# Moving the first group's input RMS-norm scale from before the input projection to the evacuation of its results

A Trainium2 kernel in raw Bass, reviewed for correctness before it was run.

## The reference

~~~python
import math
import jax, jax.numpy as jnp
from jax import lax
import numpy as np
D_MODEL = 1024
BATCH = 1
SEQ = 512
DEPTH = 1
SB_HEADS = 8
SB_HEAD_DIM = 64
SB_WIDTH = SB_HEADS * SB_HEAD_DIM
SB_BLOCK = 128
GDN_HEADS = 4
GDN_HEAD_DIM = 128
GDN_WIDTH = GDN_HEADS * GDN_HEAD_DIM
GDN_CONV = 4
GDN_CHUNK = 64
D_MIX = SB_WIDTH + GDN_WIDTH
D_IN = 3 * SB_WIDTH + 4 * GDN_WIDTH + 2 * GDN_HEADS
PEER_HEADS = 8
PEER_NKEYS = 128
PEER_EXPERTS = PEER_NKEYS * PEER_NKEYS
PEER_DKEY = 256
PEER_HALF = PEER_DKEY // 2
PEER_TOPK = 16
PEER_TOKEN_BLOCK = 128
EPS = 1e-6
kernel_name = 'hybrid_stickbreak_gdn_peer'
def rms_norm(x, g):
    xf = x.astype(jnp.float32)
    y = xf * lax.rsqrt(jnp.mean(xf * xf, axis=-1, keepdims=True) + EPS)
    return (y * g.astype(jnp.float32)).astype(x.dtype)
def l2_normalize(x):
    return x * lax.rsqrt(jnp.sum(x * x, axis=-1, keepdims=True) + EPS)
def stick_breaking_attention(q, k, v):
    dtype = v.dtype
    q, k, v = (t.astype(jnp.float32) for t in (q, k, v))
    seq, head_dim = q.shape[2], q.shape[3]
    scale = head_dim ** -0.5
    outs = []
    for blk in range(seq // SB_BLOCK):
        start, end = blk * SB_BLOCK, (blk + 1) * SB_BLOCK
        z = jnp.einsum('bhqd,bhkd->bhqk', q[:, :, start:end], k[:, :, :end]) * scale
        causal = jnp.arange(end)[None, :] < (start + jnp.arange(SB_BLOCK))[:, None]
        log_keep = jnp.where(causal, jax.nn.log_sigmoid(-z), 0.0)
        rest = lax.cumsum(log_keep, axis=3, reverse=True) - log_keep
        weights = jnp.where(causal, jnp.exp(jax.nn.log_sigmoid(z) + rest), 0.0)
        outs.append(jnp.einsum('bhqk,bhkd->bhqd', weights, v[:, :, :end]))
    return jnp.concatenate(outs, axis=2).astype(dtype)
def causal_depthwise_conv(x, w):
    width, seq = w.shape[0], x.shape[1]
    xp = jnp.pad(x, ((0, 0), (width - 1, 0), (0, 0)))
    return sum(w[i] * xp[:, i:i + seq] for i in range(width))
def gated_delta_rule_chunked(q, k, v, g, beta):
    bsz, heads, seq, dk = q.shape
    dv = v.shape[-1]
    c = GDN_CHUNK
    n = seq // c
    q, k, v = (t.reshape(bsz, heads, n, c, -1) for t in (q, k, v))
    g = g.reshape(bsz, heads, n, c)
    beta = beta.reshape(bsz, heads, n, c)
    gc = lax.cumsum(g, axis=3)
    lower_incl = jnp.tril(jnp.ones((c, c), dtype=bool))
    lower_strict = jnp.tril(jnp.ones((c, c), dtype=bool), -1)
    diff = gc[..., :, None] - gc[..., None, :]
    decay_in = jnp.exp(jnp.where(lower_incl, diff, -jnp.inf))
    k_beta = k * beta[..., None]
    a_mat = jnp.where(lower_strict, jnp.einsum('bhnid,bhnjd->bhnij', k_beta, k) * decay_in, 0.0)
    eye = jnp.eye(c, dtype=q.dtype)
    t_inv = lax.linalg.triangular_solve(a_mat + eye, jnp.broadcast_to(eye, a_mat.shape),
                                        left_side=True, lower=True, unit_diagonal=True)
    u = jnp.einsum('bhnij,bhnjd->bhnid', t_inv, v * beta[..., None])
    w = jnp.einsum('bhnij,bhnjd->bhnid', t_inv, k_beta * jnp.exp(gc)[..., None])
    attn_intra = jnp.where(lower_incl, jnp.einsum('bhnid,bhnjd->bhnij', q, k) * decay_in, 0.0)
    q_dec = q * jnp.exp(gc)[..., None]
    k_dec = k * jnp.exp(gc[..., -1:] - gc)[..., None]
    chunk_decay = jnp.exp(gc[..., -1])
    def step(state, inp):
        q_c, k_c, u_c, w_c, a_c, d_c = inp
        v_new = u_c - jnp.einsum('bhcd,bhde->bhce', w_c, state)
        o_c = jnp.einsum('bhcd,bhde->bhce', q_c, state) + jnp.einsum('bhij,bhje->bhie', a_c, v_new)
        state = state * d_c[..., None, None] + jnp.einsum('bhcd,bhce->bhde', k_c, v_new)
        return state, o_c
    xs = tuple(jnp.moveaxis(t, 2, 0) for t in (q_dec, k_dec, u, w, attn_intra, chunk_decay))
    state0 = jnp.zeros((bsz, heads, dk, dv), dtype=q.dtype)
    _, o = lax.scan(step, state0, xs)
    return jnp.moveaxis(o, 0, 2).reshape(bsz, heads, seq, dv)
def gated_deltanet(qkv, z, a, b, conv_w, a_log, dt_bias, out_g):
    bsz, seq, _ = qkv.shape
    dtype = qkv.dtype
    f32 = jnp.float32
    qkv = jax.nn.silu(causal_depthwise_conv(qkv.astype(f32), conv_w.astype(f32)))
    qkv = qkv.reshape(bsz, seq, 3, GDN_HEADS, GDN_HEAD_DIM).transpose(2, 0, 3, 1, 4)
    q = l2_normalize(qkv[0]) * GDN_HEAD_DIM ** -0.5
    k = l2_normalize(qkv[1])
    v = qkv[2]
    beta = jax.nn.sigmoid(b.astype(f32)).transpose(0, 2, 1)
    g = (-jnp.exp(a_log.astype(f32)) * jax.nn.softplus(a.astype(f32) + dt_bias.astype(f32))).transpose(0, 2, 1)
    o = gated_delta_rule_chunked(q, k, v, g, beta)
    o = rms_norm(o.transpose(0, 2, 1, 3), out_g) * jax.nn.silu(
        z.astype(f32).reshape(bsz, seq, GDN_HEADS, GDN_HEAD_DIM))
    return o.reshape(bsz, seq, GDN_WIDTH).astype(dtype)
def peer_ffn(h, w_q, keys1, keys2, u_tab, v_tab):
    bsz, seq, d = h.shape
    tokens = bsz * seq
    hf = h.reshape(tokens, d)
    q = (hf @ w_q).astype(jnp.float32).reshape(tokens, PEER_HEADS, 2, PEER_HALF)
    s1 = jnp.einsum('thd,hnd->thn', q[:, :, 0], keys1.astype(jnp.float32))
    s2 = jnp.einsum('thd,hnd->thn', q[:, :, 1], keys2.astype(jnp.float32))
    v1, i1 = lax.top_k(s1, PEER_TOPK)
    v2, i2 = lax.top_k(s2, PEER_TOPK)
    cand_score = (v1[..., :, None] + v2[..., None, :]).reshape(tokens, PEER_HEADS, PEER_TOPK * PEER_TOPK)
    cand_id = (i1[..., :, None] * PEER_NKEYS + i2[..., None, :]).reshape(tokens, PEER_HEADS, PEER_TOPK * PEER_TOPK)
    top_score, pos = lax.top_k(cand_score, PEER_TOPK)
    expert_id = jnp.take_along_axis(cand_id, pos, axis=-1)
    gate = jax.nn.softmax(top_score, axis=-1)
    n_blocks = tokens // PEER_TOKEN_BLOCK
    sel = PEER_HEADS * PEER_TOPK
    xs = (hf.reshape(n_blocks, PEER_TOKEN_BLOCK, d),
          expert_id.reshape(n_blocks, PEER_TOKEN_BLOCK, sel),
          gate.reshape(n_blocks, PEER_TOKEN_BLOCK, sel))
    def block(args):
        xb, idb, gb = args
        u_sel = u_tab[idb].astype(jnp.float32)
        act = jax.nn.gelu(jnp.einsum('tkd,td->tk', u_sel, xb.astype(jnp.float32)), approximate=False)
        return jnp.einsum('tk,tkd->td', gb * act, v_tab[idb].astype(jnp.float32))
    y = lax.map(block, xs)
    return y.reshape(bsz, seq, d).astype(h.dtype)
def hybrid_layer(x, norm1_g, w_in, sb_q_norm_g, sb_k_norm_g, sb_out_norm_g, gdn_conv_w, gdn_a_log,
                 gdn_dt_bias, gdn_out_norm_g, w_out, norm2_g, peer_w_q, peer_keys1, peer_keys2,
                 peer_u, peer_v):
    bsz, seq, _ = x.shape
    h = rms_norm(x, norm1_g)
    proj = h @ w_in
    o1 = 3 * SB_WIDTH
    o2 = o1 + 3 * GDN_WIDTH
    o3 = o2 + GDN_WIDTH
    sb = proj[..., :o1].reshape(bsz, seq, 3, SB_HEADS, SB_HEAD_DIM)
    gdn_qkv = proj[..., o1:o2]
    gdn_z = proj[..., o2:o3]
    gdn_a = proj[..., o3:o3 + GDN_HEADS]
    gdn_b = proj[..., o3 + GDN_HEADS:]
    q = rms_norm(sb[:, :, 0], sb_q_norm_g).transpose(0, 2, 1, 3)
    k = rms_norm(sb[:, :, 1], sb_k_norm_g).transpose(0, 2, 1, 3)
    v = sb[:, :, 2].transpose(0, 2, 1, 3)
    sb_o = stick_breaking_attention(q, k, v).transpose(0, 2, 1, 3)
    sb_o = rms_norm(sb_o, sb_out_norm_g).reshape(bsz, seq, SB_WIDTH)
    gdn_o = gated_deltanet(gdn_qkv, gdn_z, gdn_a, gdn_b, gdn_conv_w, gdn_a_log, gdn_dt_bias, gdn_out_norm_g)
    x = x + jnp.concatenate([sb_o, gdn_o], axis=-1) @ w_out
    x = x + peer_ffn(rms_norm(x, norm2_g), peer_w_q, peer_keys1, peer_keys2, peer_u, peer_v)
    return x
def setup_inputs(seed: int = 0) -> dict:
    key = jax.random.key(seed)
    ks = jax.random.split(key, 17)
    f32 = jnp.float32
    L = DEPTH
    def nrm(k, shape, scale):
        return jax.random.normal(k, shape, f32) * scale
    def gain(k, shape):
        return 1.0 + 0.02 * jax.random.normal(k, shape, f32)
    dt = jnp.exp(jax.random.uniform(ks[8], (L, GDN_HEADS), f32, math.log(1e-3), math.log(1e-1)))
    return {
        'x': jax.random.normal(ks[0], (BATCH, SEQ, D_MODEL), f32),
        'norm1_g': gain(ks[1], (L, D_MODEL)),
        'w_in': nrm(ks[2], (L, D_MODEL, D_IN), D_MODEL ** -0.5),
        'sb_q_norm_g': gain(ks[3], (L, SB_HEAD_DIM)),
        'sb_k_norm_g': gain(ks[4], (L, SB_HEAD_DIM)),
        'sb_out_norm_g': gain(ks[5], (L, SB_HEAD_DIM)),
        'gdn_conv_w': nrm(ks[6], (L, GDN_CONV, 3 * GDN_WIDTH), GDN_CONV ** -0.5),
        'gdn_a_log': jnp.log(jax.random.uniform(ks[7], (L, GDN_HEADS), f32, 1.0, 16.0)),
        'gdn_dt_bias': dt + jnp.log(-jnp.expm1(-dt)),
        'gdn_out_norm_g': gain(ks[9], (L, GDN_HEAD_DIM)),
        'w_out': nrm(ks[10], (L, D_MIX, D_MODEL), D_MIX ** -0.5),
        'norm2_g': gain(ks[11], (L, D_MODEL)),
        'peer_w_q': nrm(ks[12], (L, D_MODEL, PEER_HEADS * PEER_DKEY), D_MODEL ** -0.5),
        'peer_keys1': nrm(ks[13], (L, PEER_HEADS, PEER_NKEYS, PEER_HALF), PEER_HALF ** -0.5),
        'peer_keys2': nrm(ks[14], (L, PEER_HEADS, PEER_NKEYS, PEER_HALF), PEER_HALF ** -0.5),
        'peer_u': nrm(ks[15], (L, PEER_EXPERTS, D_MODEL), D_MODEL ** -0.5),
        'peer_v': nrm(ks[16], (L, PEER_EXPERTS, D_MODEL), PEER_TOPK ** -0.5),
    }
def reference(x, norm1_g, w_in, sb_q_norm_g, sb_k_norm_g, sb_out_norm_g, gdn_conv_w, gdn_a_log,
              gdn_dt_bias, gdn_out_norm_g, w_out, norm2_g, peer_w_q, peer_keys1, peer_keys2,
              peer_u, peer_v):
    for layer in range(DEPTH):
        x = hybrid_layer(x, norm1_g[layer], w_in[layer], sb_q_norm_g[layer], sb_k_norm_g[layer],
                         sb_out_norm_g[layer], gdn_conv_w[layer], gdn_a_log[layer], gdn_dt_bias[layer],
                         gdn_out_norm_g[layer], w_out[layer], norm2_g[layer], peer_w_q[layer],
                         peer_keys1[layer], peer_keys2[layer], peer_u[layer], peer_v[layer])
    return x
_drawn_inputs = setup_inputs
def setup_inputs(seed=0):
    import zlib
    import numpy as np
    out = dict(_drawn_inputs(seed))
    spreads = {}
    factors = {'sb_q_norm_g': 5.552,
     'sb_k_norm_g': 6.448,
     'sb_out_norm_g': 3.399,
     'gdn_out_norm_g': 15.256,
     'norm2_g': 13.034}
    for name, (base, spread) in spreads.items():
        noise = np.random.default_rng([zlib.crc32(name.encode()), seed]).standard_normal(out[name].shape)
        drawn = base * np.exp(spread * noise) if base else spread * noise
        out[name] = __import__('jax').numpy.asarray(drawn.astype(out[name].dtype))
    for name, factor in factors.items():
        out[name] = (out[name] * factor).astype(out[name].dtype)
    return out
~~~

## The kernel before

This version passed the check below.

Parts that the change does not touch are left out, as marked.

~~~python
import math
from contextlib import ExitStack
import concourse.bass as bass
from concourse import mybir
ALU = mybir.AluOpType
ACT = mybir.ActivationFunctionType
AX = mybir.AxisListType
F32 = mybir.dt.float32
I32 = mybir.dt.int32
U32 = mybir.dt.uint32
P = 128
D = 1024
T = 512
NT = T // P
DC = D // P
SBH, SBD = 8, 64
SBW = SBH * SBD
GH, GD = 4, 128
GW = GH * GD
CONV = 4
EPS = 1e-6
COL_GQ, COL_Z = 3 * SBW, 3 * SBW + 3 * GW
COL_AB = COL_Z + GW
PH, NKEYS, HALF, TOPK = 8, 128, 128, 16
KEY_BITS = 7
NS = 2 * PH
SEL = PH * TOPK
NEG = -1.0e30
LOWEST = -3.0e38
NL = 7
KB = 256
GT = 2
NG = NT // GT
TG = GT * P
BLOCK_COL = {"gq": COL_GQ, "gk": COL_GQ + GW, "gv": COL_GQ + 2 * GW, "z": COL_Z,
             "sq": 0, "sk": SBW, "sv": 2 * SBW}
CHANNELS = ("gq", "gk", "gv")
BY_TOKENS = ("z", "sk", "sq", "sv")
DHALF = DC // 2
BLOCKS = [["gk", "gq", "gv", "z", "sk", "sq", "sv"], ["sk", "sq", "sv", "gk", "gq", "gv", "z"]]
WCOLS = 256
NBLK = 2 * len(BLOCKS[0])
NUNIT = 2 * NBLK
WRING = [3, 2]
AT_ONCE = [4, 2, 1, 1]
# ... lines 46 to 48 left out
UH = 2
UK = UH * TOPK
NQ = P // UK
LAG = UK + 4
UNITS = NT * PH // UH
ZG, ZW = 36, 32
CHOOSE_AT, CHOOSE_EVERY = SEL - 20, 14
LINKS = 13
# ... lines 57 to 67 left out
LINK_AT = link_places()
CHOICES = [(0, 0)] + sorted({choice[:2] for links in LINK_AT.values() for choice in links})
SOFT_BEFORE = 8
WEIGH_BEFORE, WEIGH_AFTER = [UK - 4, UK - 3, UK - 2], [1, 2, 3]
PAIRS = 9 * UK
QUAD = 4
QUADS = (NT * SEL - PAIRS) // QUAD
QUAD_ROWS = 9
SINGLE = NT * SEL - QUAD
LATE = NT * SEL - 8
HEAD_SOFT = 6
SOFT = {UK * (k + 1) - SOFT_BEFORE: k for k in range(PAIRS // UK)}
# ... lines 80 to 93 left out
CONSUMED = consumed()
PAIR_KB = [130 + 8 * a for a in range(9)] + [48 + 8 * a for a in range(4)] + [16 + 8 * a for a in range(4)] + [203]
# ... lines 96 to 107 left out
PAIR_AT = pair_slots()
# ... lines 109 to 126 left out
def recur(t):
    return [("nw", t, 0), ("vn", t, 0), ("os", t, 0), ("st", t, 0), ("on", t, 0)]
def stick(tiles, ahead):
    steps = [(t, i) for t in tiles for i in range(SBH // AT_ONCE[t])]
    out = []
# ... lines 132 to 136 left out
STICKS = [step[1:] for tiles in ([0, 1], [2, 3]) for step in stick(tiles, 2) if step[0] == "z"]
# ... lines 138 to 140 left out
ROUTE = [0, 1, 4, 8, 12, 16, 20, 23]
def by_tokens(t, i):
    return t > 0 or i > 1
def first_group():
    after = {0: [("ga", 0, 0)], 1: [("silu", 0, 0), ("ga", 0, 1)], 4: [("silu", 0, 3), ("sqr", 0, 0)],
             5: [("ss", 0, 0), ("silu", 0, 4), ("ga", 0, 2)], 8: [("silu", 0, 7), ("sqr", 0, 1)],
             9: [("ss", 0, 1), ("silu", 0, 8)],
             10: [("silu", 0, 9), ("qk", 0, 0), ("qk", 1, 0)], 13: [("mv", 0, 0)], 14: [("mv", 1, 0), ("mk", 0, 0)],
             15: [("mk", 1, 0)], 18: [("sn", 0, 1)], 19: [("sn", 1, 1)], 20: [("sback", 0, 1)],
             21: [("sback", 1, 1)], 22: [("sn", 0, 0)], 23: [("sn", 1, 0)], 24: [("sback", 0, 0)], 25: [("sback", 1, 0)]}
    head, late = [], []
    for u in range(NUNIT):
        at = head if u <= 5 else late
        at.append(("proj", 0, u))
        at += after[u] if u in after else [("silu", 0, u - 1)] if 1 <= u <= 12 else []
    chains = []
    for a, b in zip(inverse(0), inverse(1)):
        chains += [a, b]
    out = [("xsq", 0, 0), ("xsc", 0, 0)] + [("ht", 0, i) for i in range(DC // 2 - 1)] + [("rb", 0, 0), ("ht", 0, DC // 2 - 1)]
    out += head + spread(late, chains)
    out += [("z", 0, 0), ("z", 0, 1), ("nw", 0, 0), ("sp", 0, 0), ("r", 0, 0), ("vn", 0, 0), ("sp", 0, 1), ("r", 0, 1),
            ("o", 0, 0), ("os", 0, 0), ("o", 0, 1), ("osn", 0, 0), ("on", 0, 0), ("nw", 1, 0), ("st", 0, 0),
            ("z", 1, 0), ("z", 1, 1), ("sp", 1, 0), ("sp", 1, 1), ("mix", 0, 0), ("mix", 0, 1), ("r", 1, 0),
            ("wo", 0, 0), ("add", 0, 0), ("wo", 0, 1), ("add", 0, 1), ("n2", 0, 0), ("vn", 1, 0), ("z", 1, 2),
            ("h2T", 0, 0), ("h2T", 0, 1), ("os", 1, 0), ("sp", 1, 2), ("q1", 0, 0), ("st", 1, 0), ("s1", 0, 0), ("choose", 0, 0),
            ("r", 1, 1), ("z", 1, 3), ("sp", 1, 3), ("choose", 0, 1), ("o", 1, 0), ("o", 1, 1), ("r", 1, 2), ("q1", 0, 1),
            ("o", 1, 2), ("r", 1, 3), ("s1", 0, 1), ("o", 1, 3), ("osn", 1, 0), ("on", 1, 0)]
    out += [("q", 0, 1), ("s", 0, 1), ("mix", 1, 0), ("mix", 1, 1), ("wo", 1, 0), ("wo", 1, 1), ("add", 1, 0), ("add", 1, 1),
            ("n2", 1, 0), ("xsq", 1, 0), ("q", 0, 2)]
    return out + [("h2T", 1, 0), ("h2T", 1, 1), ("qt", 0, 2), ("q", 1, 0), ("s", 0, 2), ("qt", 1, 0), ("q", 1, 1),
                  ("s", 1, 0), ("qt", 1, 1), ("s", 1, 1)]
ON_AT = 2
HELD = {("st", 1, 0): 0, ("on", 1, 0): ON_AT, ("add", 1, 0): 9, ("add", 1, 1): 9, ("n2", 1, 0): 9}
LAST_QUERIES = {26: [("q", 0, 3)], 28: [("qt", 0, 3)], 29: [("s", 0, 3)], 33: [("q", 1, 2)], 34: [("qt", 1, 2)],
# ... lines 175 to 192 left out
SCALE_AT, BEGIN = 32, 40
DELTA = 143
LEVELS = DELTA + 8
RECUR = LEVELS + 4 * NL
MIXED = RECUR + 20
END = MIXED + 14
# ... lines 199 to 260 left out
def layer_kernel(nc, x, norm1_g, w_in, w_ab, sb_q_norm_g, sb_k_norm_g, sb_out_norm_g, gdn_conv_w, gdn_a_log,
# ... lines 262 to 267 left out
    BEFORE, AT = first_group(), places()
    ORDER = BEFORE + [step for n in sorted(AT) for step in AT[n]]
# ... lines 270 to 278 left out
    BEFORE_USES = {b: max(n for step, (bb, n) in USE.items() if bb == b) for b in range(8)}
    UNITS_DONE = [step for step in ORDER if step[0] == "proj" and unit(step[1], step[2])[0] in CHANNELS]
    NORMED = [step for step in ORDER if step[0] == "sn"]
    HALVED = [step[1:] for step in ORDER if step[0] == "proj" and unit(*step[1:])[0] in BY_TOKENS and unit(*step[1:])[1:] == (0, 1)]
    with ExitStack() as ctx:
        def sb(name, shape, dt=F32):
            return ctx.enter_context(nc.sbuf_tensor(name, shape, dt))
        def sem(name):
            return ctx.enter_context(nc.semaphore(name))
# ... lines 288 to 298 left out
        S = at(189, GH, P)
# ... lines 300 to 304 left out
        wab = at(187.5, DC, 2 * GH)
        halo = at(187.75, 3 * GH, CONV - 1)
        rs_k, rq, rq2, brs, lnrs = (at(188 + 0.0625 * i, NT, GH) for i in range(5))
        xsc, xss = at(188.375, NT), at(188.5625, NT)
        ea, nea = at(188.4375, GH), at(188.5, GH)
        hT = [at(16, DC, TG), at(138, DC, TG)]
        wbuf = [[at(24 + 8 * i, DC, WCOLS) for i in range(3)], [at(146 + 8 * i, DC, WCOLS) for i in range(2)]]
        wbuf_rows = [[at(24 + 8 * i, DHALF, 2 * WCOLS) for i in range(3)], [at(146 + 8 * i, DHALF, 2 * WCOLS) for i in range(2)]]
        junk = [[at(16, D), at(20, D)], [at(170, D), at(174, D)]]
        diag = [at(126, GT, P), at(178, GT, P)]
        raw = [[at(138, TG + CONV - 1), at(139.03125, TG + CONV - 1)], [at(134, TG + CONV - 1), at(135.03125, TG + CONV - 1)]]
        conv = [[at(140.25, TG), at(141.25, TG)], [at(182, TG), at(183, TG)]]
        gkT = [at(112, GH, TG), at(162, GH, TG)]
        gqT = [at(116, GH, TG), at(166, GH, TG)]
        gvT = [at(120, GH, TG), at(170, GH, TG)]
        ztok = [at(170, GT, GW), at(174, GT, GW)]
        stage = {"sk": [at(142.25, GT, SBW), at(174, GT, SBW)], "sq": [at(146.25, GT, SBW), at(178, GT, SBW)]}
        squares = [at(150.25, GT, SBW), at(182, GT, SBW)]
        gsq = [at(154.25, GH, TG), at(178, GH, TG)]
        sqT = [at(174, SBH // 2, TG), at(170, SBH // 2, TG)]
        ez = [[at(122, 512), at(124, 512)], [at(174, 512), at(176, 512)]]
        sp_ = [ez[0], [at(178, 512), at(180, 512)]]
        wts = [[at(126, 512), at(128, 512)], [at(182, 512), at(184, 512)]]
        behind = [at(136.25, 2 * P), at(101, 2 * P)]
        osb = [at(178, GT, SBW), at(130, GT, SBW)]
# ... lines 330 to 344 left out
        UB, VB = 8, 10
# ... lines 346 to 348 left out
        FIRST = 10
        first_row = [at(k, D) for k in (8, 12, 80, 84, 174, 122, 126, 170, 178, 182)]
        EARLY, EARLY_AT = 8, 29
# ... lines 352 to 391 left out
        psum = ctx.enter_context(nc.psum_tensor("psum", [P, 8, 512], F32))
# ... lines 393 to 417 left out
        def bank_for(kind, t, i=0, slot=0):
            return bank[USE[kind, t, i, slot][0]]
        def heads(v):
            return v.rearrange("p (h i) -> p h i", h=GH)
        def half_of(v, lv, second):
# ... lines 423 to 452 left out
        def _(sp):
            def w_block(g, b):
                block_ = BLOCK_COL[BLOCKS[g][b // 2]] // WCOLS + b % 2
                slot = b % WRING[g]
                if b >= WRING[g]:
# ... lines 458 to 460 left out
                    else:
                        sp.wait_ge(*filled("proj", g, last))
                sp.dma_start(wbuf[g][slot], w_in[block_]).then_inc(w_block_in[g][slot], 16)
            for t in range(GT):
                sp.dma_start(xs[:, t], x_d[:, t]).then_inc(x_in[t], 16)
            w_block(0, 0)
            sp.dma_start(g1c[:], norm1_g).then_inc(s["g1_in"], 16)
            sp.dma_start(wab, w_ab).then_inc(s["wab_in"], 16)
            for dst, src in pars:
                sp.dma_start(dst, src).then_inc(s["par_in"], 16)
            for b in range(1, NBLK):
                w_block(0, b)
# ... lines 473 to 478 left out
            for c in range(5):
                sp.dma_start(w_out_s[0][c], w_out_d[:, c]).then_inc(s["wout_in"], 16)
            sp.wait_ge(*filled("proj", 0, NUNIT - 1))
            sp.wait_ge(*filled("sback", 1, 0))
            for half in range(2):
                for c in range(DC):
                    sp.dma_start(w_q_h[half][c], w_q_d[:, c, half * NS // 2 * HALF:(half + 1) * NS // 2 * HALF]).then_inc(s["wq_in"], 16)
            sp.dma_start(keysT, keys_t[0].rearrange("a d n -> d a n")).then_inc(s["keys_in"], 16)
            sp.wait_ge(*filled("os", 0))
            sp.dma_start(g2b, norm2_g[0].partition_broadcast(P)).then_inc(s["g2_in"], 16)
# ... lines 489 to 512 left out
            sp.wait_ge(*filled("mix", 3, 1))
            sp.dma_start(keysT, keys_t[0].rearrange("a d n -> d a n")).then_inc(s["keys_in"], 16)
            sp.wait_ge(*filled("wo", 3, 1))
            for c in (3, 4, 5, 7):
# ... lines 517 to 528 left out
        def _(pool):
            pool.memset(ones[:], 1.0)
            pool.drain()
            def tri(dst, src, op, base, cm, step, fill):
                return pool.affine_select(out=dst, in_=src, compare_op=op, fill=fill, base=base,
                                          pattern=[[step, P]], channel_multiplier=cm)
# ... lines 535 to 644 left out
        def _(pe):
# ... lines 646 to 650 left out
            def project(g, u):
# ... lines 652 to 656 left out
                if name in BY_TOKENS:
# ... lines 658 to 663 left out
                    if part:
                        mm.then_inc(filled("proj", g, u)[0], 1)
                    elif k:
                        mm.then_inc(s["halved"], 1)
                    return
                w = wbuf[g][slot]
                for dc in range(DC):
                    if u == 0:
                        pe.wait_ge(*turned(g, dc))
                    mm = pe.matmul(ps[:, 0:TG], w[:, dc, k * P:(k + 1) * P], hT[g][:, dc], start=dc == 0, stop=dc == DC - 1)
                mm.then_inc(filled("proj", g, u)[0], 1)
            def gate_steps(g, i):
                if i == 0:
# ... lines 677 to 680 left out
                    for k in range(GT):
                        for dc in range(DC):
                            mm = pe.matmul(ps[:, k * 2 * GH:(k + 1) * 2 * GH], hT[g][:, dc, k * P:(k + 1) * P], wab[:, dc],
                                           start=dc == 0, stop=dc == DC - 1)
                    mm.then_inc(filled("ga", g, 0)[0], 1)
                elif i == 2:
                    ps = claim("ga", g, 2)
# ... lines 688 to 692 left out
                    pe.matmul(ps[:, n:2 * n], tri_gt[:], gall, start=True, stop=True)
                    pe.matmul(ps[:, 2 * n:3 * n], ones[:], gall, start=True, stop=True).then_inc(filled("ga", g, 2)[0], 1)
            def attention(kind, t, i):
                n, w = STICKS.index((t, i)), AT_ONCE[t] * P
# ... lines 697 to 727 left out
                else:
                    ps = claim("o", t, i)
                    if i == 0:
                        for u in range(unit_of(g, "sv", 1, 0), unit_of(g, "sv", 1, 1) + 1):
                            pe.wait_ge(*read("proj", g, u))
                    pe.wait_ge(*read("z", t, i))
                    for hh, h in enumerate(step_heads(t, i)):
# ... lines 735 to 738 left out
            def delta(kind, t, i):
# ... lines 740 to 776 left out
                elif kind == "y":
# ... lines 778 to 787 left out
                    for h in range(GH):
                        if i:
                            mm = pe.matmul(b[:, half_cols[h]], XW[t][:, h], half_of(TT[t][:, h], i, 1), start=True, stop=True)
                        else:
                            mm = pe.transpose(b[:, cols[h]], XW[t][:, h], ident[:])
                    mm.then_inc(filled("y", t, i, int(two))[0], 1)
                elif kind in ("mk", "mv"):
                    ps = claim(kind, t)
# ... lines 796 to 830 left out
            def step_(kind, t, i):
                if kind == "ht" and t == 0:
                    for k in range(GT):
                        for j in range(DC // 2) if i == 0 and k == 0 else [i] if k else []:
                            ps = claim("ht", 0, j)
                            for c in range(2):
                                if j == 0 and c == 0:
                                    pe.wait_ge(x_in[k], 16)
                                mm = pe.transpose(ps[:, c * TG + k * P:c * TG + (k + 1) * P], xs[:, k, (2 * j + c) * P:(2 * j + c + 1) * P], ident[:])
                    mm.then_inc(filled("ht", 0, i)[0], 1)
                elif kind == "rb":
                    ps = claim("rb", 0)
                    pe.wait_ge(s["diag_rdy"], 1)
                    pe.matmul(ps[:, 0:TG], ones[:], diag[0].rearrange("p k c -> p (k c)"), start=True, stop=True).then_inc(filled("rb", 0)[0], 1)
                elif kind == "ht":
                    ps = claim("ht", t, i)
                    pe.wait_ge(s["diag_rdy"], t + 1)
                    for k in range(GT):
                        mm = pe.matmul(ps[:, k * P:(k + 1) * P], xs[:, GT * t + k, i * P:(i + 1) * P], diag[t][:, k], start=True, stop=True)
                    mm.then_inc(filled("ht", t, i)[0], 1)
                elif kind == "proj":
                    project(t, i)
# ... lines 853 to 904 left out
                elif kind == "h2T":
                    ps = claim("h2T", t, i)
                    pe.wait_ge(s["h2_half"], 2 * t + i + 1)
                    for c in range(4):
                        mm = pe.transpose(ps[:, c * P:(c + 1) * P], h2[t][:, (4 * i + c) * P:(4 * i + c + 1) * P], ident[:])
                    mm.then_inc(filled("h2T", t, i)[0], 1)
                elif kind == "q":
                    ps = claim("q", t, i)
                    if i == 0:
                        for a in range(2):
                            pe.wait_ge(*read("h2T", t, a))
                    if i % 2 == 0:
                        pe.wait_ge(s["wq_in"], 16 * DC * (3 if t >= GT else 1 + i // 2))
# ... lines 918 to 924 left out
                            w, at_ = w_q_h[0][c], j
                            mm = pe.matmul(ps[:, j % 4 * P:(j % 4 + 1) * P], w[:, at_ * HALF:(at_ + 1) * HALF], h2T[t][:, c],
                                           start=c == 0, stop=c == DC - 1)
                    mm.then_inc(filled("q", t, i)[0], 1)
                elif kind == "q1":
                    ps = claim("q1", 0, i)
                    if i == 0:
                        for a in range(2):
                            pe.wait_ge(*read("h2T", 0, a))
                        pe.wait_ge(s["wq_in"], 16 * DC)
                    for j in range(2 * i, 2 * i + 2):
                        for c in range(DC):
                            mm = pe.matmul(ps[:, j * P:(j + 1) * P], w_q_h[0][c][:, j * HALF:(j + 1) * HALF], h2T[0][:, c],
                                           start=c == 0, stop=c == DC - 1)
                    mm.then_inc(filled("q1", 0, i)[0], 1)
                elif kind == "s1":
                    ps = claim("s1", 0, i)
                    pe.wait_ge(*read("q1", 0, i))
                    pe.wait_ge(s["keys_in"], 16)
                    for j in range(2 * i, 2 * i + 2):
                        mm = pe.matmul(ps[:, j * NKEYS:(j + 1) * NKEYS], qs[0][:, j], keysT[:, j], start=True, stop=True)
                    mm.then_inc(filled("s1", 0, i)[0], 1)
                elif kind == "qt":
                    ps = claim("qt", t, i)
                    pe.wait_ge(*read("q", t, i))
                    for j in range(4):
                        mm = pe.transpose(ps[:, j * P:(j + 1) * P], qs[t % 2][:, 4 * i + j], ident[:])
                    mm.then_inc(filled("qt", t, i)[0], 1)
                elif kind == "s":
                    ps = claim("s", t, i)
                    pe.wait_ge(*read("qt" if by_tokens(t, i) else "q", t, i))
                    pe.wait_ge(s["keys_in"], 16 * (t // GT + 1))
                    for j in range(4 * i, 4 * i + 4):
# ... lines 958 to 1025 left out
        def _(act):
            def gate_steps(g, i):
                tiles = of(g)
                if i == 1:
# ... lines 1030 to 1036 left out
                    act.drain()
                    act.activation(gt2[:, tiles], gt2[:, tiles], ACT.Ln, bias=1.0).then_inc(s["gate_act"], 1)
                elif i == 2:
                    act.wait_ge(*filled("ga", g, 2))
                    act.preload_act_table_set("natural_log_exp_and_others")
                    sums = bank_for("ga", g, 2)[:, 0:3 * GT * GH].rearrange("p (a t h) -> p a t h", a=3, t=GT)
                    act.mul(ngc[:, tiles], sums[:, 0], -1.0)
                    act.activation(egc[:, tiles], sums[:, 0], ACT.Exp)
                    act.activation(ekd[:, tiles], sums[:, 1], ACT.Exp)
                    act.activation(etot[:, tiles], sums[:, 2], ACT.Exp).then_inc(read("ga", g, 2)[0], 1)
                    act.wait_ge(s["rs_rdy"], 2 * g + 1)
                    act.activation(lnrs[:, tiles], rs_k[:, tiles], ACT.Ln).then_inc(s["gate_act"], 1)
            def projected(g, u):
                name, part, k = unit(g, u)
                if name in BY_TOKENS and not part:
                    return
                ps = bank_for("proj", g, u)[:, 0:TG if name in CHANNELS else SBW]
                act.wait_ge(*filled("proj", g, u))
                if name in CHANNELS:
                    n = UNITS_DONE.index(("proj", g, u))
                    if n >= 2:
                        act.wait_ge(s["conv_done"], n - 1)
                    ins = act.copy(raw[g][n % 2][:, CONV - 1:], ps)
                elif name == "z":
                    ins = act.activation(ztok[g][:, k], ps, ACT.Silu)
                else:
                    dst = sv[g] if name == "sv" else stage[name][g]
                    ins = act.copy(dst[:, k], ps)
                ins.then_inc(read("proj", g, u)[0], 1)
            def silu(g, u):
                name, part, k = unit(g, u)
                n = UNITS_DONE.index(("proj", g, u))
                act.wait_ge(s["conv_done"], n + 1)
                dst = {"gk": gkT, "gq": gqT, "gv": gvT}[name][g][:, 2 * part + k]
                act.activation(dst, conv[g][n % 2], ACT.Silu).then_inc(s["silu_done"], 1)
            def attention(kind, t, i):
                n, g = STICKS.index((t, i)), t // GT
# ... lines 1074 to 1098 left out
            def step_(kind, t, i):
                g = t // GT
                if kind == "xsq":
# ... lines 1102 to 1112 left out
                    if t:
                        act.drain()
                        act.activation(xroot, xss[:, GT * t:GT * t + GT], ACT.Ln, bias=eps, scale=1.0 / D)
                        act.drain()
                        act.activation(xroot, xroot, ACT.Exp, scale=-0.5).then_inc(s["root_rdy"], 1)
                elif kind == "xsc" and t == 0:
                    act.wait_ge(s["eps_rdy"], 1)
# ... lines 1120 to 1122 left out
                    act.drain()
                    act.activation(xroot, xroot, ACT.Exp, scale=-0.5).then_inc(s["root_rdy"], 1)
                elif kind == "ht" and t:
                    act.wait_ge(*filled("ht", t, i))
                    act.activation(hT[t][:, i], bank_for("ht", t, i)[:, 0:TG], ACT.Copy, scale=g1c[:, i:i + 1]).then_inc(read("ht", t, i)[0], 1)
                elif kind == "proj":
                    projected(t, i)
# ... lines 1130 to 1148 left out
                elif kind == "sback":
                    act.wait_ge(*filled("sback", t, i))
                    act.activation((skT if i else sqT)[g][:, :, t % GT * P:(t % GT + 1) * P], heads(bank_for("sback", t, i)), ACT.Copy,
                                   scale=sgc[:, i:i + 1]).then_inc(read("sback", t, i)[0], 1)
                elif kind in ("z", "r", "o"):
                    attention(kind, t, i)
                elif kind == "bc":
                    act.wait_ge(*filled("bc", t))
                    if t == 3:
                        for i in range(SBH // AT_ONCE[3]):
                            act.wait_ge(*filled("o", 3, i))
                    act.activation(qdT[t], heads(bank_for("bc", t)), ACT.Exp).then_inc(s["qd_rdy"], 1)
                    act.wait_ge(*read("bc", t))
                    for h in range(GH):
# ... lines 1163 to 1178 left out
                elif kind in ("nw", "vn"):
                    act.wait_ge(*filled(kind, t))
                    act.copy((nwT if kind == "nw" else nv)[t], heads(bank_for(kind, t))).then_inc(read(kind, t)[0], 1)
                elif kind == "os":
                    act.wait_ge(*filled("os", t))
                    if t == 3:
                        act.wait_ge(s["on_rdy"], 3)
                    act.activation(og_sq[t], bank_for("os", t), ACT.Square)
                    act.copy(og[g][:, t % GT], bank_for("os", t)).then_inc(read("os", t)[0], 1)
                elif kind == "osn":
                    act.drain()
                    act.activation(osb_sq[t], osb[g] if t >= GT else osb[g][:, t], ACT.Square).then_inc(s["osq_rdy"], 1)
                    if t < GT:
                        act.wait_ge(s["osum_rdy"], t + 1)
                        act.activation(oroot, st[:, 1, 0:GH + SBH], ACT.Ln)
                        act.drain()
                        act.activation(oroot, oroot, ACT.Exp, scale=-0.5).then_inc(s["oroot_rdy"], 1)
                elif kind == "n2" and t < GT:
                    act.wait_ge(s["nsum_rdy"], t + 1)
                    act.activation(nroot, st[:, 1, 0:1], ACT.Ln)
                    act.drain()
                    act.activation(nroot, nroot, ACT.Exp, scale=-0.5).then_inc(s["nroot_rdy"], 1)
                elif kind == "mix":
                    act.wait_ge(*filled("mix", t, i))
# ... lines 1203 to 1207 left out
                elif kind == "h2T":
                    act.wait_ge(*filled("h2T", t, i))
                    if t == 1 and i == 0:
                        act.wait_ge(s["u_free"], FIRST)
                    elif t and i == 0:
                        act.wait_ge(*filled("q", t - 1, 3))
                    act.copy(h2T[t][:, 4 * i:4 * i + 4], heads(bank_for("h2T", t, i))).then_inc(read("h2T", t, i)[0], 1)
                elif kind == "q":
                    act.wait_ge(*filled("q", t, i))
                    if t >= 2:
                        act.wait_ge(*linked(t - 2, PH - 1, 3))
                    elif t == 1 and i == 0:
                        act.wait_ge(s["u_free"], 7)
                    act.copy(qs[t % 2][:, 4 * i:4 * i + 4], heads(bank_for("q", t, i))).then_inc(read("q", t, i)[0], 1)
                elif kind in ("q1", "s1"):
                    act.wait_ge(*filled(kind, 0, i))
                    two = slice(2 * i, 2 * i + 2)
                    act.copy(qs[0][:, two], heads(bank_for(kind, 0, i))[:, two]).then_inc(read(kind, 0, i)[0], 1)
                    if kind == "s1" and i == 0:
                        load_h2(0)
                elif kind == "qt":
                    act.wait_ge(*filled("qt", t, i))
                    act.copy(qs[t % 2][:, 4 * i:4 * i + 4], heads(bank_for("qt", t, i))).then_inc(read("qt", t, i)[0], 1)
                elif kind == "s":
                    act.wait_ge(*filled("s", t, i))
                    act.copy(qs[t % 2][:, 4 * i:4 * i + 4], heads(bank_for("s", t, i))).then_inc(read("s", t, i)[0], 1)
            def soft(k):
                v = gates[k * UK // SEL % 2][:, k * UK % SEL:k * UK % SEL + UK]
                act.wait_ge(*linked(k * UH // PH, k * UH % PH + UH - 1, 7))
                act.activation(v, v, ACT.Exp).then_inc(s["e_out"], 1)
            def finish(i):
                for half in range(2):
                    if half:
                        act.wait_ge(s["v_free"], SEL * (i + 1))
                    else:
                        act.wait_ge(s["y_half"], i + 1)
                    act.copy(xs[:, i, half * 512:(half + 1) * 512], bank[y_bank[i][half]]).then_inc(s["y_out"], 1)
            def load_h2(i):
                act.wait_ge(s["h2_half"], 2 * i + 2)
# ... lines 1247 to 1308 left out
            act.wait_ge(s["v_free"], NT * SEL)
            act.copy(xs[:, NT - 1, 0:512], bank[y_bank[NT - 1][0]]).then_inc(s["y_out"], 1)
            act.wait_ge(s["last_out"], 1)
            act.dma_start(out_d[:, NT - 1, 512:1024], xs[:, NT - 1, 512:1024]).then_inc(s["stored"], 16)
        @block.vector
        def _(dve):
            def rsqrt(dst, v, n, add):
                t = st[:, 2, 0:dst.shape[-1]]
                w = st[:, 1, 0:dst.shape[-1]]
# ... lines 1318 to 1323 left out
                for _ in range(3):
# ... lines 1325 to 1329 left out
                    dve.drain()
            def newton(dst, root, w):
                t = st[:, 2, 0:dst.shape[-1]]
                dve.scalar_tensor_tensor(t, root, -0.5, w, ALU.mult, ALU.mult)
# ... lines 1334 to 1338 left out
            def scale_x(g):
# ... lines 1340 to 1355 left out
                        dve.wait_ge(*filled("mix", 1, i))
                for k in range(GT):
                    ins = dve.tensor_scalar(diag[g][:, k], ident[:], xsc[:, n + k:n + k + 1], None, ALU.mult)
                ins.then_inc(s["diag_rdy"], 1)
            def conv_unit(g, u):
                name, part, k = unit(g, u)
                n = UNITS_DONE.index(("proj", g, u))
                ch = CHANNELS.index(name) * GH + 2 * part + k
                if n == 0:
                    dve.wait_ge(s["consts"], 1)
                    dve.wait_ge(s["par_in"], 16 * len(pars))
                r, c, w = raw[g][n % 2], conv[g][n % 2], cwc[:, ch]
                dve.wait_ge(*read("proj", g, u))
                dve.tensor_copy(r[:, 0:CONV - 1], halo[:, ch])
                if n >= 2:
                    dve.wait_ge(s["silu_done"], n - 1)
                dve.drain()
                dve.tensor_scalar(c, r[:, 0:TG], w[:, 0:1], None, ALU.mult)
                if g == 0:
                    dve.tensor_copy(halo[:, ch], r[:, TG:TG + CONV - 1])
                for j in range(1, CONV):
                    dve.drain()
                    ins = dve.scalar_tensor_tensor(c, r[:, j:j + TG], w[:, j:j + 1], c, ALU.mult, ALU.add)
                ins.then_inc(s["conv_done"], 1)
            def gate_steps(g, i):
                tiles = of(g)
                if i == 0:
                    dve.wait_ge(*filled("ga", g, 0))
                    dve.wait_ge(s["par_in"], 16 * len(pars))
                    ps = bank_for("ga", g, 0)[:, 0:GT * 2 * GH].rearrange("p (t c) -> p t c", t=GT)
                    dve.tensor_copy(ab[:, tiles], ps).then_inc(read("ga", g, 0)[0], 1)
                    dve.drain()
                    dve.tensor_tensor(gt1[:, tiles], ab[:, tiles, 0:GH], abc[:, GH:].unsqueeze(1).to_broadcast([P, GT, GH]), ALU.add)
                    dve.drain()
                    dve.scalar_tensor_tensor(gt2[:, tiles], gt1[:, tiles], -1.0, gt1[:, tiles], ALU.mult, ALU.min).then_inc(s["gate_dve"], 1)
                elif i == 1:
                    dve.wait_ge(s["gate_act"], 2 * g + 1)
                    dve.drain()
                    dve.scalar_tensor_tensor(gt1[:, tiles], gt1[:, tiles], 0.0, gt2[:, tiles], ALU.max, ALU.add)
                    dve.tensor_scalar(gt3[:, tiles], gt3[:, tiles], 1.0, None, ALU.add)
                    dve.tensor_scalar(nea, ea, -1.0, None, ALU.mult)
                    dve.drain()
                    dve.reciprocal(beta[:, tiles], gt3[:, tiles])
# ... lines 1399 to 1458 left out
            def delta(kind, t, i):
# ... lines 1460 to 1471 left out
                elif kind == "kk":
                    dve.wait_ge(*filled("kk", t))
                    dve.wait_ge(s["dec_rdy"], t + 1)
                    dve.tensor_tensor(AT_[t], heads(bank_for("kk", t)), decT[t], ALU.mult).then_inc(read("kk", t)[0], 1)
                elif kind == "qk":
                    dve.wait_ge(*filled("qk", t))
                    dve.wait_ge(s["dec_rdy"], t + 1)
                    dve.tensor_tensor(qdT[t], qdT[t], gqT[g][:, :, tile_], ALU.mult)
                    dve.tensor_tensor(attnT[t], heads(bank_for("qk", t)), decT[t], ALU.mult).then_inc(read("qk", t)[0], 1)
                elif kind == "x":
                    dve.wait_ge(*filled("x", t, i))
# ... lines 1483 to 1495 left out
                elif kind == "y":
# ... lines 1497 to 1499 left out
                    if two:
                        v = halves_of(TI[t], i, 0)
                        dve.wait_ge(*filled("y", t, i))
                        dve.tensor_tensor(v, v, bank_for("y", t, i)[:, 0:GH * P // 2].rearrange("p (m z) -> p m z", z=1 << i), ALU.subtract
                                          ).then_inc(read("y", t, i)[0], 1)
                    dve.wait_ge(*filled("y", t, i, int(two)))
                    if i:
                        v = halves_of(TT[t], i, 1)
                        dve.tensor_tensor(v, v, got[:, 0:GH * P // 2].rearrange("p (m z) -> p m z", z=1 << i), ALU.subtract
                                          ).then_inc(read("y", t, i, int(two))[0], 1)
                    else:
                        dve.tensor_tensor(TT[t], every, heads(got), ALU.subtract).then_inc(read("y", t, i, 0)[0], 1)
                elif kind == "st":
                    dve.wait_ge(*filled("st", t))
                    dve.drain()
                    dve.tensor_tensor(S, S, etot[:, t].unsqueeze(2).to_broadcast([P, GH, P]), ALU.mult)
                    dve.drain()
                    dve.tensor_tensor(S, S, heads(bank_for("st", t)), ALU.add).then_inc(read("st", t)[0], 1)
                    dve.drain()
                    dve.engine_nop().then_inc(s["s_rdy"], 1)
                elif kind == "on":
# ... lines 1521 to 1525 left out
                    for u in range(unit_of(g, "z", 1, 0), unit_of(g, "z", 1, 1) + 1):
                        dve.wait_ge(*read("proj", g, u))
                    dve.drain()
                    dve.tensor_reduce(ss, heads(og_sq[t]), AX.X, ALU.add)
# ... lines 1530 to 1553 left out
            def square_half(t, i):
                if i == 0 and t:
                    dve.wait_ge(s["h2p_rdy"], t)
                    dve.wait_ge(*filled("h2T", t - 1, 1))
                half = slice(i * 512, (i + 1) * 512)
                dve.drain()
# ... lines 1560 to 1566 left out
            def norm2(t):
# ... lines 1568 to 1580 left out
                else:
                    dve.wait_ge(s["h2p_rdy"], t)
                    dve.wait_ge(*filled("h2T", t - 1, 1))
                dve.drain()
                dve.tensor_tensor_reduce(h2[t], xt, xt, 1.0, 0.0, ALU.mult, ALU.add, st[:, 3, 0:1])
                dve.drain()
                rsqrt(st[:, 0, 0:1], st[:, 3, 0:1], 1.0 / D, EPS)
                dve.scalar_tensor_tensor(h2[t], xt, st[:, 0, 0:1], g2b, ALU.mult, ALU.mult).then_inc(s["h2_half"], 2)
            def step_(kind, t, i):
                g = t // GT
                if kind == "xsc":
                    scale_x(t)
                elif kind == "ht" and t == 0:
                    if i == 0:
                        dve.wait_ge(s["g1_in"], 16)
                        dve.wait_ge(*filled("rb", 0))
                        dve.tensor_copy(conv[0][1], bank_for("rb", 0)[:, 0:TG]).then_inc(read("rb", 0)[0], 1)
                        dve.drain()
                    dve.wait_ge(*filled("ht", 0, i))
                    for c in range(2):
                        ins = dve.scalar_tensor_tensor(hT[0][:, 2 * i + c], bank_for("ht", 0, i)[:, c * TG:(c + 1) * TG], g1c[:, 2 * i + c:2 * i + c + 1],
                                                       conv[0][1], ALU.mult, ALU.mult)
                    ins.then_inc(read("ht", 0, i)[0], 1)
                elif kind == "proj" and unit(t, i)[0] in CHANNELS:
                    conv_unit(t, i)
                elif kind == "ga":
                    gate_steps(t, i)
                elif kind == "ss":
                    lengths(t, i)
                elif kind == "sn":
                    dve.wait_ge(s["sq_rdy"], NORMED.index(("sn", t, i)) + 1)
                    v, sq = stage["sk" if i else "sq"][g], squares[g]
                    if g == 0:
                        v, sq = v[:, t], sq[:, t]
# ... lines 1615 to 1842 left out
_OUTS = ((1, T, D), "float32")
def kernel(**inputs):
# ... lines 1845 to 1864 left out
    for name in ("x", "norm1_g", "w_in", "w_ab", "sb_q_norm_g", "sb_k_norm_g", "sb_out_norm_g", "gdn_conv_w", "gdn_a_log",
# ... lines 1866 to 1868 left out
        args.append(nc.dram_tensor(f"in_{name}", v.shape, _mybir.dt.from_np(v.dtype), kind="ExternalInput").ap())
    out = nc.dram_tensor("out_0", _OUTS[0], _mybir.dt.from_np(_np.dtype(_OUTS[1])), kind="ExternalOutput").ap()
# ... lines 1871 to 1874 left out
~~~

## The change

For the first two token tiles, the projection no longer waits for the RMS statistics of `x`. `hT[0]` now holds the transposed input times the gain only. The per-token factor is applied when the projections leave PSUM: along the free axis from a broadcast row `x_scale` for the channel-major units, and as the per-partition scalar `xsc` for the token-major units and the gates. The statistics and the `rb` broadcast move behind the transposes and the first projection unit, so the tensor engine can start earlier.

~~~diff
--- before.py
+++ after.py
@@ -155,9 +155,10 @@
         at += after[u] if u in after else [("silu", 0, u - 1)] if 1 <= u <= 12 else []
     chains = []
     for a, b in zip(inverse(0), inverse(1)):
         chains += [a, b]
-    out = [("xsq", 0, 0), ("xsc", 0, 0)] + [("ht", 0, i) for i in range(DC // 2 - 1)] + [("rb", 0, 0), ("ht", 0, DC // 2 - 1)]
+    out = [("xsq", 0, 0)] + [("ht", 0, i) for i in range(DC // 2)] + [("xsc", 0, 0)]
+    head.insert(1, ("rb", 0, 0))
     out += head + spread(late, chains)
     out += [("z", 0, 0), ("z", 0, 1), ("nw", 0, 0), ("sp", 0, 0), ("r", 0, 0), ("vn", 0, 0), ("sp", 0, 1), ("r", 0, 1),
             ("o", 0, 0), ("os", 0, 0), ("o", 0, 1), ("osn", 0, 0), ("on", 0, 0), ("nw", 1, 0), ("st", 0, 0),
             ("z", 1, 0), ("z", 1, 1), ("sp", 1, 0), ("sp", 1, 1), ("mix", 0, 0), ("mix", 0, 1), ("r", 1, 0),
@@ -313,8 +314,9 @@
         junk = [[at(16, D), at(20, D)], [at(170, D), at(174, D)]]
         diag = [at(126, GT, P), at(178, GT, P)]
         raw = [[at(138, TG + CONV - 1), at(139.03125, TG + CONV - 1)], [at(134, TG + CONV - 1), at(135.03125, TG + CONV - 1)]]
         conv = [[at(140.25, TG), at(141.25, TG)], [at(182, TG), at(183, TG)]]
+        x_scale = at(205, TG)
         gkT = [at(112, GH, TG), at(162, GH, TG)]
         gqT = [at(116, GH, TG), at(166, GH, TG)]
         gvT = [at(120, GH, TG), at(170, GH, TG)]
         ztok = [at(170, GT, GW), at(174, GT, GW)]
@@ -933,17 +935,17 @@
                             pe.wait_ge(*read("h2T", 0, a))
                         pe.wait_ge(s["wq_in"], 16 * DC)
                     for j in range(2 * i, 2 * i + 2):
                         for c in range(DC):
-                            mm = pe.matmul(ps[:, j * P:(j + 1) * P], w_q_h[0][c][:, j * HALF:(j + 1) * HALF], h2T[0][:, c],
+                            mm = pe.matmul(ps[:, j % 4 * P:(j % 4 + 1) * P], w_q_h[0][c][:, j * HALF:(j + 1) * HALF], h2T[0][:, c],
                                            start=c == 0, stop=c == DC - 1)
                     mm.then_inc(filled("q1", 0, i)[0], 1)
                 elif kind == "s1":
                     ps = claim("s1", 0, i)
                     pe.wait_ge(*read("q1", 0, i))
                     pe.wait_ge(s["keys_in"], 16)
                     for j in range(2 * i, 2 * i + 2):
-                        mm = pe.matmul(ps[:, j * NKEYS:(j + 1) * NKEYS], qs[0][:, j], keysT[:, j], start=True, stop=True)
+                        mm = pe.matmul(ps[:, j % 4 * NKEYS:(j % 4 + 1) * NKEYS], qs[0][:, j], keysT[:, j], start=True, stop=True)
                     mm.then_inc(filled("s1", 0, i)[0], 1)
                 elif kind == "qt":
                     ps = claim("qt", t, i)
                     pe.wait_ge(*read("q", t, i))
@@ -1049,11 +1051,17 @@
             def projected(g, u):
                 name, part, k = unit(g, u)
                 if name in BY_TOKENS and not part:
                     return
+                if g == 0 and name in CHANNELS:
+                    return
                 ps = bank_for("proj", g, u)[:, 0:TG if name in CHANNELS else SBW]
                 act.wait_ge(*filled("proj", g, u))
-                if name in CHANNELS:
+                if g == 0:
+                    act.wait_ge(s["diag_rdy"], 1)
+                    dst = {"z": ztok[0], "sv": sv[0]}[name] if name in ("z", "sv") else stage[name][0]
+                    ins = act.activation(dst[:, k], ps, ACT.Silu if name == "z" else ACT.Copy, scale=xsc[:, k:k + 1])
+                elif name in CHANNELS:
                     n = UNITS_DONE.index(("proj", g, u))
                     if n >= 2:
                         act.wait_ge(s["conv_done"], n - 1)
                     ins = act.copy(raw[g][n % 2][:, CONV - 1:], ps)
@@ -1220,10 +1228,10 @@
                         act.wait_ge(s["u_free"], 7)
                     act.copy(qs[t % 2][:, 4 * i:4 * i + 4], heads(bank_for("q", t, i))).then_inc(read("q", t, i)[0], 1)
                 elif kind in ("q1", "s1"):
                     act.wait_ge(*filled(kind, 0, i))
-                    two = slice(2 * i, 2 * i + 2)
-                    act.copy(qs[0][:, two], heads(bank_for(kind, 0, i))[:, two]).then_inc(read(kind, 0, i)[0], 1)
+                    two = slice(2 * i % 4, 2 * i % 4 + 2)
+                    act.copy(qs[0][:, 2 * i:2 * i + 2], heads(bank_for(kind, 0, i))[:, two]).then_inc(read(kind, 0, i)[0], 1)
                     if kind == "s1" and i == 0:
                         load_h2(0)
                 elif kind == "qt":
                     act.wait_ge(*filled("qt", t, i))
@@ -1364,9 +1372,17 @@
                 if n == 0:
                     dve.wait_ge(s["consts"], 1)
                     dve.wait_ge(s["par_in"], 16 * len(pars))
                 r, c, w = raw[g][n % 2], conv[g][n % 2], cwc[:, ch]
-                dve.wait_ge(*read("proj", g, u))
+                if g == 0:
+                    if n == 0:
+                        dve.wait_ge(*filled("rb", 0))
+                        dve.tensor_copy(x_scale, bank_for("rb", 0)[:, 0:TG]).then_inc(read("rb", 0)[0], 1)
+                        dve.drain()
+                    dve.wait_ge(*filled("proj", 0, u))
+                    dve.tensor_tensor(r[:, CONV - 1:], bank_for("proj", 0, u)[:, 0:TG], x_scale, ALU.mult).then_inc(read("proj", 0, u)[0], 1)
+                else:
+                    dve.wait_ge(*read("proj", g, u))
                 dve.tensor_copy(r[:, 0:CONV - 1], halo[:, ch])
                 if n >= 2:
                     dve.wait_ge(s["silu_done"], n - 1)
                 dve.drain()
@@ -1382,9 +1398,13 @@
                 if i == 0:
                     dve.wait_ge(*filled("ga", g, 0))
                     dve.wait_ge(s["par_in"], 16 * len(pars))
                     ps = bank_for("ga", g, 0)[:, 0:GT * 2 * GH].rearrange("p (t c) -> p t c", t=GT)
-                    dve.tensor_copy(ab[:, tiles], ps).then_inc(read("ga", g, 0)[0], 1)
+                    if g == 0:
+                        dve.tensor_tensor(ab[:, tiles], ps, xsc[:, tiles].unsqueeze(2).to_broadcast([P, GT, 2 * GH]), ALU.mult
+                                          ).then_inc(read("ga", g, 0)[0], 1)
+                    else:
+                        dve.tensor_copy(ab[:, tiles], ps).then_inc(read("ga", g, 0)[0], 1)
                     dve.drain()
                     dve.tensor_tensor(gt1[:, tiles], ab[:, tiles, 0:GH], abc[:, GH:].unsqueeze(1).to_broadcast([P, GT, GH]), ALU.add)
                     dve.drain()
                     dve.scalar_tensor_tensor(gt2[:, tiles], gt1[:, tiles], -1.0, gt1[:, tiles], ALU.mult, ALU.min).then_inc(s["gate_dve"], 1)
@@ -1592,15 +1612,12 @@
                     scale_x(t)
                 elif kind == "ht" and t == 0:
                     if i == 0:
                         dve.wait_ge(s["g1_in"], 16)
-                        dve.wait_ge(*filled("rb", 0))
-                        dve.tensor_copy(conv[0][1], bank_for("rb", 0)[:, 0:TG]).then_inc(read("rb", 0)[0], 1)
-                        dve.drain()
                     dve.wait_ge(*filled("ht", 0, i))
                     for c in range(2):
-                        ins = dve.scalar_tensor_tensor(hT[0][:, 2 * i + c], bank_for("ht", 0, i)[:, c * TG:(c + 1) * TG], g1c[:, 2 * i + c:2 * i + c + 1],
-                                                       conv[0][1], ALU.mult, ALU.mult)
+                        ins = dve.tensor_scalar(hT[0][:, 2 * i + c], bank_for("ht", 0, i)[:, c * TG:(c + 1) * TG], g1c[:, 2 * i + c:2 * i + c + 1],
+                                                None, ALU.mult)
                     ins.then_inc(read("ht", 0, i)[0], 1)
                 elif kind == "proj" and unit(t, i)[0] in CHANNELS:
                     conv_unit(t, i)
                 elif kind == "ga":
~~~

## The check

The check is the build for the chip, then a run in the instruction-level simulator with its race detector on. The run must end, and the outputs must be finite and agree with the reference within bounds. The ways it can end:

A. it passes
B. a data race: two accesses to the same memory (SBUF, PSUM or DRAM) that nothing orders, a PSUM bank conflict among them
C. a semaphore race: a wait that different increments can meet, or an increment or clear that is not ordered with a wait and can change what the wait sees
D. deadlock or hang: instructions wait on each other for ever, whether the build finds the cycle, the simulator stops, or the run times out
E. NaN or inf turns up in an output or on the way
F. wrong values: finite, but they differ from the reference by more than the check allows
G. a read of memory that was never written or still holds another tile's data, or an access out of bounds
H. the build refuses the kernel: no space, an operand or instruction that the hardware rules do not allow, or a check of the builder such as low-precision accumulation
I. the chip stops the program with an error

## The review, before the run

**Least trusted place: the memory under `hT[0]`.** `junk = [[at(16, D), at(20, D)], ...]` gives `junk[0]` two 4 KB tiles, 16–20 KB and 20–24 KB. `hT = [at(16, DC, TG), ...]` takes 8·256·4 B = 8 KB, 16–24 KB. The two coincide exactly. `junk[0]` has one tile per token tile, which fits the elementwise output of the scalar engine's squaring step `("xsq", 0, 0)`. That body is not shown.

Before the change the overlay was ordered by a chain. ACT squares and `root_rdy` led to `scale_x` on DVE and `diag_rdy`. That released PE's `rb`, and DVE waited for `filled("rb", 0)` before its first write of `hT[0]`.

The change deletes that wait from the `ht` step and moves `xsc` after all four `ht` steps. DVE now waits only for `g1_in` and `filled("ht", 0, i)`. PE's transposes need `x_in[k]`, the identity and fresh banks, and nothing from ACT.

ACT starts from the same `x_in`. Its Square of tile 0, if ACT does that one too, writes 16–20 KB, where DVE's `ht` 0 and 1 write. Its Square of tile 1 writes 20–24 KB, where `ht` 2 and 3 write. No semaphore joins the two. The Trainium skill (the architecture overview) says engines run in parallel and synchronise only through semaphores, so program order in `ORDER` does not help.

If DVE does part of the squaring inside `scale_x(0)`, the outcome is no better. It would then overwrite finished `hT[0]` while PE's `proj` reads it after `turned` alone. The accesses stay unordered.

**`x_scale` at 205–206 KB.** DVE writes it once at `n == 0`, drains, and only DVE reads it. `PAIR_KB` has an entry at 203, but those gathers follow routing, which follows these reads on DVE. Hidden allocations near 205 are a small residual risk.

**`raw[0]`.** Its writer moves from ACT to DVE. Reads and rewrites are now on one queue, with drains in each unit, so dropping ACT's `conv_done` wait is sound. The halo columns and the body are disjoint and drained before use.

**`xsc`.** ACT waits for `diag_rdy` ≥ 1, which the diagonal operations that read `xsc` raise, so it is complete. The gates read it on DVE after `scale_x`.

**Deadlock.** PE runs `ht` 0–3, `proj` 0, `rb`. DVE runs `ht` 0–3, `xsc`, then waits for `rb` and `proj` 0. `diag_rdy` comes before DVE's wait, and `rb` needs nothing later from DVE provided its bank is not the one `proj` 0 holds. No cycle is visible.

**Counts and banks.** Each channel unit still gets one `read` increment, now from DVE, because ACT returns early. Token-major units still get one at `part` 1. `USE` holds bank and use number, so mixed readers are ordered by `claim` and `filled`. The number of bank uses is unchanged. `rb` swaps places with one `ht` and `proj` 0.

**Numerics and shapes.** The factor depends on the token alone, so it commutes with the projection. Channel units have tokens along the free axis, matching `x_scale`. Token units have tokens on partitions, matching `xsc[:, k:k+1]`. The gates broadcast it as [128, 2, 8]. Every group 0 consumer is covered: `gq`, `gk`, `gv`, `z`, `sk`, `sq`, `sv` and `ga`.

**`q1` and `s1`.** `i` is 0 or 1, so `j` runs 0–3 and `j % 4` equals `j`. The slices are unchanged.

**Operand rules.** The new DVE operations take one PSUM input and one SBUF input. `ACT.Copy` with a pointer scale is already used elsewhere.

Chances: A 8%, B 80%, C 1%, D 2%, E 1%, F 4%, G 2%, H 2%, I 0%.

Forecast: B.

## The result

The version failed with a data race.

~~~text
RaceCondition: Single-core race (core 0)
WRITE(arena) without proper synchronization with prior op WRITE(arena) which is Activation instruction #1, but this WRITE is only synchronized with Activation instructions through #0.
Prior Instruction I-7211 : ACT Activation wait:S[x1_in]>=16 out=[dt.float32@arena_set+5120:[[54016, 128], [1, 1024]], dt.float32@arena_set+48273:[[54016, 128], [1, 1]]] in=[dt.float32@arena_set+1024:[[54016, 128], [1, 1024]], 0, 1, 0] func=ActivationFunctionType.Square  update:S[xss_rdy]++1
Current Instruction I-8587 : DVE TensorScalarPtr wait:S[bank6_full]>=1 out=[dt.float32@arena_set+5120:[[54016, 128], [1, 256]]] in=[dt.float32@psum_set+3072:[[4096, 128], [1, 256]], dt.float32@g1c_set+4:[[8, 128], [1, 1]]] op0=AluOpType.mult reverse0=False op1=AluOpType.bypass reverse1=False apply_transpose=False is_tensor_scalar_addr=False is_scalar_tensor_tensor=False is_tensor_tensor_scan=False negate_second_output=False 
~~~

## The repair

A later version passed the same check. Against the failing version:

~~~diff
--- before.py
+++ after.py
@@ -305,19 +305,19 @@
         sb_mask, nones = at(186, P), at(186.5, P)
         wab = at(187.5, DC, 2 * GH)
         halo = at(187.75, 3 * GH, CONV - 1)
         rs_k, rq, rq2, brs, lnrs = (at(188 + 0.0625 * i, NT, GH) for i in range(5))
         xsc, xss = at(188.375, NT), at(188.5625, NT)
         ea, nea = at(188.4375, GH), at(188.5, GH)
         hT = [at(16, DC, TG), at(138, DC, TG)]
         wbuf = [[at(24 + 8 * i, DC, WCOLS) for i in range(3)], [at(146 + 8 * i, DC, WCOLS) for i in range(2)]]
         wbuf_rows = [[at(24 + 8 * i, DHALF, 2 * WCOLS) for i in range(3)], [at(146 + 8 * i, DHALF, 2 * WCOLS) for i in range(2)]]
-        junk = [[at(16, D), at(20, D)], [at(170, D), at(174, D)]]
+        junk = [[at(80, D), at(84, D)], [at(170, D), at(174, D)]]
         diag = [at(126, GT, P), at(178, GT, P)]
         raw = [[at(138, TG + CONV - 1), at(139.03125, TG + CONV - 1)], [at(134, TG + CONV - 1), at(135.03125, TG + CONV - 1)]]
         conv = [[at(140.25, TG), at(141.25, TG)], [at(182, TG), at(183, TG)]]
         x_scale = at(205, TG)
         gkT = [at(112, GH, TG), at(162, GH, TG)]
         gqT = [at(116, GH, TG), at(166, GH, TG)]
         gvT = [at(120, GH, TG), at(170, GH, TG)]
         ztok = [at(170, GT, GW), at(174, GT, GW)]
         stage = {"sk": [at(142.25, GT, SBW), at(174, GT, SBW)], "sq": [at(146.25, GT, SBW), at(178, GT, SBW)]}
~~~

## Why

The fault is an overlay whose ordering the change removed. `hT = [at(16, DC, TG), ...]` places `hT[0]` at 16 KB with 8 · 256 floats, so it ends at 24 KB. `junk = [[at(16, D), at(20, D)], ...]` places the two 1024-float scratch rows for squaring at 16–20 KB and 20–24 KB. The two regions share every byte.

The tool's numbers match this layout. They count floats, so 1 KB is 256.

- **Prior instruction.** This is ACT's `Square`, writing 1024 floats from 5120, which is 20 KB or `junk[0][1]`. Its other output, 48273, is one past `xss` at 188.5625 KB (48272). With the wait on `x1_in`, this is the square of token tile 1.
- **Current instruction.** This is DVE's new `tensor_scalar`, writing 256 floats from 5120. `hT[0]` starts at 4096, and 4096 + 4 · 256 = 5120, so this is chunk 4. The scalar `g1c_set+4` agrees. Chunk `2 * i + c` equals 4 at `i` = 2, `c` = 0 of the `ht` steps.

Before the change, `("xsc", 0, 0)` stood ahead of every `ht` step. DVE therefore ran `scale_x(0)` before its first write of `hT[0]`. That step needs the sums of squares, so it stood behind ACT; its waits are in lines left out.

The deleted `dve.wait_ge(*filled("rb", 0))` came later in the same chain. `rb` waits for `diag_rdy`, which DVE itself raises at the end of `scale_x`.

The change puts the `ht` steps first with `("xsc", 0, 0)` after them, and drops the `rb` wait. DVE's write now waits only for `g1_in` and `filled("ht", 0, i)`, printed here as `bank6_full>=1`. PE fills that bank from `xs` by transposes that wait for the same input loads, not for ACT's square. The square raises `xss_rdy`, which DVE has not consumed by then. The detector says so: the write "is only synchronized with Activation instructions through #0", and the square is #1.

The repair changes one line. `junk[0]` moves to `at(80, D)` and `at(84, D)`, floats 20480 to 22528, so the squares no longer write under `hT[0]`. The two accesses share no byte and need no order, so this cures the fault. It also keeps the early start that the change was meant to give. The repaired version passed the same check, whose race detector reported no unordered overlap at the new place.

A wait on `xss_rdy` before the `ht` steps would also order the reported pair, but would hold the writes back until that square is done (not run).

The repaired version keeps the rest of the change: `x_scale`, the DVE writes of `raw[0]`, the scaled ACT copies, the gate product and the `j % 4` indices in `q1` and `s1`. These have nothing to do with the race.

The evidence leaves one point open. The first two `ht` steps write 16–20 KB, over `junk[0][0]`, and the report does not name them. The message says "through #0", but not whether #0 is an instruction or means that no Activation instruction was ordered before the write. It may be that the square of tile 0 was ordered, or that another engine did it. If DVE did it inside `scale_x(0)`, which now follows the `ht` steps, it would overwrite chunks 0 to 3 on its own queue, and a wait on ACT would not mend that; moving `junk[0]` does.

## On a chip

Yes, it could do harm: ACT's scratch squares could land on chunks 4 to 7 of `hT[0]` after DVE wrote them, and the group 0 projections would read wrong data. This rests on the shared addresses in the code and on the Trainium skill (the architecture overview), which says engines run in parallel and calls unsynchronised access to the same memory a real hazard. Whether the timing would make it happen on a given run is not shown.

## The review in hindsight

The forecast was right. The deciding step was turning `junk[0]` and `hT[0]` into byte ranges, then asking what still ordered them once `xsc` moved and the `rb` wait went: "The two coincide exactly." It even paired the tile 1 square with "`ht` 2 and 3"; the reported write is that of `ht` 2.

Two details need a remark. The review allowed for the tile 0 square being ACT's as well and extended "No semaphore joins the two" to it and `ht` 0 and 1. The report names only tile 1, so that part is not confirmed; the review did allow for DVE doing part of the squaring.

It also named the deleted `rb` wait as part of the old ordering. That chain was real but not needed for the order: `rb` waits for `diag_rdy`, which DVE raises in `scale_x`, so the old position of `xsc` on DVE's own queue already gave the order. Moving that step is what lost it.

## What to carry to other kernels

When a step moves earlier in a kernel with hand-placed buffers, convert every buffer it reads or writes to byte ranges and list what else lives there, scratch outputs that nobody reads included. A wait or step that looks needed only for its data may also be what makes an overlay safe. For each overlap, name the semaphore, or chain of semaphores, that still orders the two engines after the move. If there is none, move one buffer and check its new place in the same way, or add a wait and check that what it waits for does not itself stand behind the wait.
